# A change to a kernel

A Trainium2 kernel in Tile. Each change is traced through the code before it is run; then its result is given, and at the end why.

## The inputs

From the reference program:

~~~python
D_MODEL = 1024
BATCH = 1
SEQ = 512
DEPTH = 1
DEC_BATCH = 1
DEC_SEQ = 512
PAST_LEN = 128
PLE_DIM = 256
M_HEADS = 4
M_QK = 128
M_V = 256
M_CHUNK = 64
M_CONV = 5
A_HEADS = 8
A_NOPE = 128
A_ROPE = 64
A_V = 128
Q_LORA = 256
KV_LORA = 256
ROPE_THETA = 10000.0
Q_BLOCK = 128
D_FF = -(-(8 * D_MODEL) // (3 * 256)) * 256
EPS = 1e-6
M_QK_W = 2 * M_HEADS * M_QK
M_V_W = M_HEADS * M_V
M_GATE_W = 4 * M_HEADS
MERGE_W = 2 * D_MODEL
IN_SIZES = (M_QK_W, M_V_W, M_V_W, M_GATE_W, Q_LORA, KV_LORA, A_ROPE, MERGE_W)
IN_W = M_QK_W + 2 * M_V_W + M_GATE_W + Q_LORA + KV_LORA + A_ROPE + MERGE_W
kernel_name = "hybrid_mlstm_mla_encoder"
_drawn_inputs = setup_inputs
def setup_inputs(seed: int = 0) -> dict:
    key = jax.random.key(seed)
    ks = jax.random.split(key, 32)
    def nrm(k, shape, scale):
        return jax.random.normal(k, shape, jnp.float32) * scale
    def gain(k, shape):
        return 1.0 + 0.05 * jax.random.normal(k, shape, jnp.float32)
    i_bias = nrm(ks[10], (DEPTH, 2 * M_HEADS), 0.1)
    f_bias = 3.0 + nrm(ks[11], (DEPTH, 2 * M_HEADS), 0.5)
    return {
        "x_prompt": nrm(ks[0], (BATCH, SEQ, D_MODEL), 1.0),
        "x_sample": nrm(ks[1], (DEC_BATCH, DEC_SEQ, D_MODEL), 1.0),
        "p_prompt": nrm(ks[2], (DEPTH, BATCH, SEQ, PLE_DIM), 1.0),
        "p_sample": nrm(ks[3], (DEPTH, DEC_BATCH, DEC_SEQ, PLE_DIM), 1.0),
        "g_mix": gain(ks[4], (DEPTH, D_MODEL)),
        "w_in": nrm(ks[5], (DEPTH, D_MODEL, IN_W), D_MODEL ** -0.5),
        "b_gate": jnp.concatenate([i_bias, f_bias], axis=-1),
        "conv_w": nrm(ks[6], (DEPTH, M_CONV, M_QK_W), M_CONV ** -0.5),
        "g_mhead": gain(ks[7], (DEPTH, M_V_W)),
        "w_mo": nrm(ks[8], (DEPTH, M_V_W, D_MODEL), M_V_W ** -0.5),
        "g_q": gain(ks[9], (DEPTH, Q_LORA)),
        "w_uq": nrm(ks[12], (DEPTH, Q_LORA, A_HEADS * (A_NOPE + A_ROPE)), Q_LORA ** -0.5),
        "g_kv": gain(ks[13], (DEPTH, KV_LORA)),
        "w_ukv": nrm(ks[14], (DEPTH, KV_LORA, A_HEADS * (A_NOPE + A_V)), KV_LORA ** -0.5),
        "w_ao": nrm(ks[15], (DEPTH, A_HEADS * A_V, D_MODEL), (A_HEADS * A_V) ** -0.5),
        "w_out": nrm(ks[16], (DEPTH, D_MODEL, D_MODEL), D_MODEL ** -0.5),
        "g_ffn": gain(ks[17], (DEPTH, D_MODEL)),
        "w_gate": nrm(ks[18], (DEPTH, D_MODEL, D_FF), D_MODEL ** -0.5),
        "w_up": nrm(ks[19], (DEPTH, D_MODEL, D_FF), D_MODEL ** -0.5),
        "w_down": nrm(ks[20], (DEPTH, D_FF, D_MODEL), D_FF ** -0.5),
        "w_ple": nrm(ks[21], (DEPTH, PLE_DIM, D_MODEL), PLE_DIM ** -0.5),
        "w_ple_gate": nrm(ks[22], (DEPTH, D_MODEL, D_MODEL), D_MODEL ** -0.5),
        "g_final": gain(ks[23], (D_MODEL,)),
    }
def setup_inputs(seed=0):
    import zlib
    import numpy as np
    out = dict(_drawn_inputs(seed))
    spreads = {}
    factors = {'g_mhead': 17.293, 'g_q': 8.0, 'g_kv': 8.0, 'g_ffn': 6.006}
    for name, (base, spread) in spreads.items():
        noise = np.random.default_rng([zlib.crc32(name.encode()), seed]).standard_normal(out[name].shape)
        drawn = base * np.exp(spread * noise) if base else spread * noise
        out[name] = __import__('jax').numpy.asarray(drawn.astype(out[name].dtype))
    for name, factor in factors.items():
        out[name] = (out[name] * factor).astype(out[name].dtype)
    return out
~~~

## The kernel

This version passes the check below. Parts that the changes do not touch are left out, as marked.

~~~python
from contextlib import ExitStack
import concourse.bass as bass
import concourse.tile as tile
from concourse import mybir
from concourse._compat import with_exitstack
F32 = mybir.dt.float32
F32R = mybir.dt.float32r
I32 = mybir.dt.int32
AF = mybir.ActivationFunctionType
ALU = mybir.AluOpType
PSUM = bass.MemoryType.PSUM
DRAM = bass.MemoryType.DRAM
P = 128
T = 512
NB = T // P
G = 2
D = 1024
KD = D // P
MH = 4
AH = 8
FF = 2816
NF = FF // P
EPS = 1e-6
NEG = -1.0e30
MAGIC = 0x5F3759DF
FF_PARTS = [8, 8, 6]
COLS = dict(
# ... lines 28 to 30 left out
NCOL = 80
# ... lines 32 to 51 left out
FWD_OFF = [0, 4, 7, 9]
BWD_OFF = [0, 1, 3, 6]
@with_exitstack
def encoder_kernel(ctx: ExitStack, tc: tile.TileContext, a):
# ... lines 56 to 58 left out
        def __init__(self, e):
            self.e = e
        def __getattr__(self, name):
            f = getattr(self.e, name)
            if not pinned[0]:
                return f
            def call(*args, **kw):
                r = f(*args, **kw)
                tc.keep_in_program_order(r)
                return r
            return call
    V, S, E, GP = (Engine(e) for e in (nc.vector, nc.scalar, nc.tensor, nc.gpsimd))
    cp = ctx.enter_context(tc.tile_pool(name="const", bufs=1))
    sm = ctx.enter_context(tc.tile_pool(name="sm", bufs=1))
    dr = ctx.enter_context(tc.tile_pool(name="dr", bufs=1, space=DRAM))
    ids = [0]
    def nm(s):
        ids[0] += 1
        return f"{s}_{ids[0]}"
    class Slots:
        def __init__(self, name, side=None, **bufs):
            self.ctx = ExitStack()
            self.pool = self.ctx.enter_context(tc.tile_pool(name=name, bufs=1, side=side, reuse_waits="tile"))
            self.bufs = bufs
        def __call__(self, tag, n, dt=F32, shape=(P, T)):
            return self.pool.tile(list(shape), dt, name=nm(n), tag=tag, bufs=self.bufs[tag])
        def close(self):
            self.ctx.close()
    WP = Slots("WP", wst=2, whi=2, wlo=2)
    EV = Slots("EV", ch=2, bk=2)
    class Banks:
        def __init__(self, name, bufs, tags):
            self.ctx = ExitStack()
            self.pool = self.ctx.enter_context(tc.tile_pool(name=name, bufs=1, space=PSUM, reuse_waits="tile"))
            self.bufs = bufs
            self.tags = {n: t for t, ns in tags.items() for n in ns.split()}
        def __call__(self, n):
            t = self.tags[n]
            return self.pool.tile([P, T], F32, name=nm(n), tag=t, bufs=self.bufs[t])
    pb = [None]
    def banks(name, bufs, **tags):
        if pb[0]:
            pb[0].ctx.close()
        pb[0] = Banks(name, bufs, tags) if name else None
    def bank(n="mm"):
        return pb[0](n)
    banks("P1", dict(mm=3, sc=2, tp=2, bc=1), mm="mm", sc="sT nm", tp="ssc tpc vtp ht", bc="rbc")
    cols = cp.tile([P, NCOL], F32, name="cols")
    nc.sync.dma_start(cols, a["cols"])
    ident = cp.tile([P, P], F32, name="ident")
    def col(name, i=0):
        o = COLS[name][0] + i
        return cols[:, o : o + 1]
    one = cp.tile([P, 1], F32, name="one")
    GP.memset(one, 1.0)
    onesr = cp.tile([P, P], F32R, name="onesr")
    GP.tensor_copy(out=onesr, in_=one.to_broadcast([P, P]))
    ones = onesr.bitcast(F32)
    first = cp.tile([P, 1], F32, name="first")
    S.activation(out=first, in_=one, func=AF.Copy, scale=one)
    rcol = [cp.tile([P, 2 * NB], F32, name=f"rcol{g}") for g in range(G)]
    hg = cp.tile([P, 8], F32, name="hg")
    V.tensor_scalar(out=hg, in0=cols[:, 24:32], scalar1=0.5, scalar2=None, op0=ALU.mult)
    def lo_of(out, src, hi, e=V):
        e.tensor_tensor(out=out, in0=src, in1=hi.bitcast(F32), op=ALU.subtract)
    def split(src, sl, tag, n, e=V):
        hi = sl(tag, n + "h", F32R)
        S.copy(hi, src)
        lo = sl(tag, n + "l", F32R)
        lo_of(lo, src, hi, e)
        return hi, lo
    def weight(src):
        n = src.shape[-1]
        st = WP("wst", "wst", F32, (P, 1024))
        nc.sync.dma_start(st[:, :n], src)
        hi = WP("whi", "whi", F32R, (P, 1024))
        S.copy(hi[:, :n], st[:, :n])
        lo = WP("wlo", "wlo", F32R, (P, 1024))
        lo_of(lo[:, :n], st[:, :n], hi[:, :n])
        return hi, lo
    last_mm = [None]
    def proj1(w, x, nk=KD, off=0, bn="mm", tok=slice(0, T), mid=None):
        whi, wlo = w
        bk = bank(bn)[:, tok]
        for k in range(nk):
            c = slice(off + k * P, off + (k + 1) * P)
            if mid and k == nk - 3:
                mid()
            hi, lo = (v[:, tok] for v in x[k])
            E.matmul(bk, whi[:, c], hi, start=k == 0, stop=False)
            E.matmul(bk, whi[:, c], lo, start=False, stop=False)
            last_mm[0] = E.matmul(bk, wlo[:, c], hi, start=False, stop=k == nk - 1)
        return bk
    def w8(name):
        return weight(a["w8"][W8[name]])
    def rsqrt(src, n, scale):
        w = 8 if n <= 8 else 32
        def tl(k, dt=F32, bufs=2):
            return sm.tile([P, w], dt, name=nm(k), tag=f"{k}{w}", bufs=1 if w != 8 or k in ("ri", "ru", "rv") else bufs)[:, :n]
# ... lines 158 to 177 left out
    def sumsq(pc, sqs, b0=0, nb=NB):
        for i in range(nb):
            for k, q in enumerate(sqs):
                E.matmul(
                    pc[:, 2 * i : 2 * i + 2], q[:, (b0 + i) * P : (b0 + i + 1) * P], ones[:, 0:2],
                    start=k == 0, stop=k == len(sqs) - 1,
                )
    def spread(r, diag, b0=0, nb=NB):
        rh = sm.tile([P, 8], F32R, name=nm("rh"), tag="rh", bufs=2)[:, 0 : 2 * nb]
        V.tensor_copy(out=rh, in_=r)
        rl = sm.tile([P, 8], F32, name=nm("rl"), tag="rl", bufs=2)[:, 0 : 2 * nb]
# ... lines 189 to 200 left out
    def spread_f32(r, b0=0, nb=NB, bn="rbc"):
        bc = bank(bn)
        for i in range(nb):
            E.matmul(
                bc[:, (b0 + i) * P : (b0 + i + 1) * P], r[:, 2 * i : 2 * i + 1].to_broadcast([P, P]), ident,
                start=True, stop=True,
            )
        return bc[:, b0 * P : (b0 + nb) * P]
    def rstd_bank(sqs, n, sl, keep=None, b0=0, nb=NB):
        pc = bank("ssc")
        sumsq(pc, sqs, b0, nb)
        r = rsqrt(pc[:, 0 : 2 * nb], 2 * nb, 1.0 / n)
        if keep is not None:
            V.tensor_copy(out=keep, in_=r)
        return spread(r, lambda: sl("tr", "diag", F32R), b0, nb)
    class SumSq:
        def __init__(self, sl, tag):
            self.sl, self.tag, self.sq = sl, tag, []
        def add(self, src, keep=False, tok=slice(0, T)):
            q = self.sl(self.tag, "sq")
            S.activation(out=q[:, tok], in_=src[:, tok], func=AF.Square)
            if self.sq and not keep:
                V.tensor_tensor(out=self.sq[0][:, tok], in0=self.sq[0][:, tok], in1=q[:, tok], op=ALU.add)
            else:
                self.sq.append(q)
        def rstd_bank(self, n, b0=0, nb=NB):
            return rstd_bank(self.sq, n, self.sl, None, b0, nb)
    def gsplit(src, gcol, sl, tag, n):
        hi = sl(tag, n + "h", F32R)
        S.activation(out=hi, in_=src, func=AF.Copy, scale=gcol)
        lo = sl(tag, n + "l", F32R)
        V.scalar_tensor_tensor(out=lo, in0=src, scalar=gcol, in1=hi.bitcast(F32), op0=ALU.mult, op1=ALU.subtract)
        return hi, lo
    LAT = Slots("LAT", "right", raw=8)
    H = Slots("H", h=32, rs=2)
    MC = Slots("MC", b1=2)
    X0 = Slots("X0", x=16, raw=2, tr=15)
    R = Slots("R", "right", r=12, tr=2)
    h, rs1 = [], []
    xs = [[X0("x", "x") for _ in range(KD)] for _ in range(G)]
    def norm_x(g):
        q = xs[g]
        for k in range(KD):
            S.activation(out=q[k], in_=q[k], func=AF.Square)
        for i, j in ((0, 1), (2, 3), (4, 5), (6, 7), (0, 2), (4, 6), (0, 4)):
            V.tensor_tensor(out=q[i], in0=q[i], in1=q[j], op=ALU.add)
        t = H("rs", "rs1")
        S.copy(t, rstd_bank(q[:1], D, X0, rcol[g]))
        rs1.append(t)
    def raw(bk, sl=LAT):
        t = sl("raw", "raw")
        S.copy(t, bk)
        return t
    def split_k(g, k):
        h[g].append(gsplit(xs[g][k], col("g_mix", k), H, "h", "h"))
# ... lines 256 to 273 left out
    def split_half(i, n):
        (hi, lo), c, st_ = parts[i], half[n], (wst, wq)[i]
        S.copy(hi[:, c], st_[:, c])
        lo_of(lo[:, c], st_[:, c], hi[:, c])
    def slices(bks, g, i, *ks):
        for k in ks:
            c = slice(k * P, (k + 1) * P)
            hi, lo = h[g][k]
            (whi, wlo), bk = parts[i], bks[i]
            E.matmul(bk, whi[:, c], hi, start=k == 0, stop=False)
            E.matmul(bk, whi[:, c], lo, start=False, stop=False)
            E.matmul(bk, wlo[:, c], hi, start=False, stop=k == KD - 1)
# ... lines 286 to 322 left out
    def hproj(w, g, out, bk=None):
        V.tensor_tensor(out=out, in0=rs1[g], in1=proj1(w, h[g]) if bk is None else bk, op=ALU.mult)
        return out
    gsd = [dr.tile([64, T], F32, name=f"gsd{g}") for g in range(G)]
    rid = [dr.tile([16, T], F32, name=f"rid{i}") for i in range(2)]
    lfd = dr.tile([16, T], F32, name="lfd")
# ... lines 329 to 342 left out
    nmd = dr.tile([64, T], F32, name="nmd")
    mcols = [MC.pool.tile([P, 5, NB, 2, 4], F32, name=f"mcols{g}") for g in range(G)]
    aug = MC.pool.tile([P, 2, NB, 2], F32, name="aug")
# ... lines 346 to 348 left out
    for d in range(2):
        m = MC.pool.tile([P, P], F32, name=f"mask{d}")
        nc.sync.dma_start(m, a["mask"][d])
        masks.append(m)
    def row(n):
        return R("r", n)[0:64]
    def dense(n):
        return R.pool.tile([P, 64], F32, name=n)
# ... lines 357 to 377 left out
    def flip(dst, src):
        V.tensor_copy(out=dst[0:32], in_=src[0:32])
        V.tensor_copy(out=dst[32:64], in_=src[32:64, ::-1])
# ... lines 381 to 389 left out
    A = [row(f"A{d}") for d in range(NB)]
    V.tensor_tensor(out=A[0], in0=ri, in1=b, op=ALU.subtract)
    M = row("M")
    mprev = sm.tile([64, 4], F32, name="mprev")
# ... lines 394 to 420 left out
    for d in range(NB + 1):
# ... lines 422 to 428 left out
        for g in range(G):
            V.tensor_copy(out=mcols[g][:, d], in_=t4[:, :, :, 4 * g : 4 * g + 4])
    M1 = Slots("M1", qk=8, tr=4, to=4, va=4, S=8)
    R.close()
    M2 = Slots("M2", w=1, ph=2, pl=2, hm=2)
    hzd = [[dr.tile([P, T], F32, name=f"hzd{g}_{c}") for c in range(8)] for g in range(G)]
    mst = [None] * MH
# ... lines 436 to 503 left out
    def mlstm_chain(hd, g):
# ... lines 505 to 507 left out
        ssq = sm.tile([P, NB], F32, name=nm("ssm"), tag="ssm", bufs=2)
        dn = sm.tile([P, 2 * NB], F32, name=nm("dn"), tag="dn", bufs=2)
        rc = sm.tile([P, 2 * NB], F32, name=nm("rc"), tag="rc", bufs=2)
        for d in range(2):
# ... lines 512 to 519 left out
            w = M2("w", "w", F32, (P, 10 * P))
            phi = M2("ph", "ph", F32R, (P, 10 * P))
            plo = M2("pl", "pl", F32R, (P, 10 * P))
            offs = FWD_OFF if d == 0 else BWD_OFF
            for j in range(NB):
# ... lines 525 to 542 left out
                for j in js:
                    n = offs[j] + (i - j if d == 0 else i)
                    pc = slice(n * P, (n + 1) * P)
                    terms += [
                        (phi[:, pc], va[g][0][:, j, :]), (phi[:, pc], va[g][1][:, j, :]), (plo[:, pc], va[g][0][:, j, :])
                    ]
                for n, (l, r) in enumerate(terms):
                    E.matmul(bk, l, r, start=n == 0, stop=n == len(terms) - 1)
                e = NB * d + i
                S.activation(out=dn[:, e : e + 1], in_=bk[:, 256:257], func=AF.Abs)
                V.tensor_scalar(
                    out=dn[:, e : e + 1], in0=dn[:, e : e + 1], scalar1=mcols[g][:, 4, i, d, hd : hd + 1],
                    scalar2=None, op0=ALU.max,
                )
                V.reciprocal(out=rc[:, e : e + 1], in_=dn[:, e : e + 1])
                if d == 0:
                    S.activation(out=hm[:, i, :], in_=bk[:, 0:256], func=AF.Copy, scale=rc[:, e : e + 1])
                else:
                    V.scalar_tensor_tensor(
                        out=hm[:, i, :], in0=bk[:, 0:256], scalar=rc[:, e : e + 1], in1=hm[:, i, :],
                        op0=ALU.mult, op1=ALU.add,
                    )
                    S.activation(out=bk[:, 0:256], in_=hm[:, i, :], func=AF.Square, accum_out=ssq[:, i : i + 1])
        rs = rsqrt(ssq, NB, 1.0 / 256)
        for i in range(NB):
            V.tensor_scalar(out=hm[:, i, :], in0=hm[:, i, :], scalar1=rs[:, i : i + 1], scalar2=None, op0=ALU.mult)
        for c in range(2):
            tp = bank("ht")
            for i in range(NB):
                E.transpose(tp[:, i * P : (i + 1) * P], hm[:, i, c * P : (c + 1) * P], ident)
            zt = EV("ch", "hz")
            V.tensor_tensor(out=zt, in0=to[g][c], in1=tp, op=ALU.mult)
            nc.sync.dma_start(hzd[g][2 * hd + c], zt)
    def lat_norms():
        pairs = [(n, gn, g) for n, gn in (("ckv", "g_kv"), ("cq", "g_q")) for g in range(G)]
        pc = bank("ssc")
        for j, (n, gn, g) in enumerate(pairs):
            sq = [M1("tr", "sq") for _ in range(2)]
            for i in range(2):
                S.activation(out=sq[i], in_=early[f"{n}{i}", g], func=AF.Square)
            GP.tensor_tensor(out=sq[0], in0=sq[0], in1=sq[1], op=ALU.add)
            sumsq(pc[:, 8 * j : 8 * j + 8], sq[:1])
        ro = sm.tile([P, 32], F32, name="ro")
        for j, (n, gn, g) in enumerate(pairs):
            c = slice(8 * j, 8 * j + 8)
            V.tensor_tensor(out=ro[:, c], in0=pc[:, c], in1=rcol[g], op=ALU.mult)
            V.tensor_tensor(out=ro[:, c], in0=ro[:, c], in1=rcol[g], op=ALU.mult)
        r = rsqrt(ro, 32, 1.0 / 256)
        for j, (n, gn, g) in enumerate(pairs):
            c = slice(8 * j, 8 * j + 8)
            V.scalar_tensor_tensor(
                out=r[:, c], in0=r[:, c], scalar=SCALE if n == "cq" else 1.0, in1=rcol[g], op0=ALU.mult, op1=ALU.mult
            )
            bc = spread(r[:, c], lambda: M1("tr", "diag", F32R))
            for i in range(2):
                t = early[f"{n}{i}", g]
                V.scalar_tensor_tensor(out=t, in0=t, scalar=col(gn, i), in1=bc, op0=ALU.mult, op1=ALU.mult)
    mlstm_proj(0)
    for hd in range(MH):
        for g in range(G):
            if (hd, g) == LATN:
                lat_norms()
            mlstm_chain(hd, g)
        if hd < MH - 1:
            mlstm_proj(hd + 1)
    tmd = [[dr.tile([P, T], F32, name=f"tmd{g}_{c}") for c in range(KD)] for g in range(G)]
    tad = [[dr.tile([P, T], F32, name=f"tad{g}_{c}") for c in range(KD)] for g in range(G)]
    def merge_gate(name, dst, c):
        w = w8(f"{name}{c}")
        for g in range(G):
            t = hproj(w, g, EV("bk", "tg"))
            S.activation(out=t, in_=t, func=AF.Tanh, scale=0.5)
            nc.sync.dma_start(dst[g][c], t)
    bulk = [(n, d, c) for c in range(KD) for n, d in (("gm", tmd), ("ga", tad))]
    for _ in range(BULK[0]):
        merge_gate(*bulk.pop(0))
    M2.close()
    M1.close()
    MC.close()
    banks("P2", dict(pj=2, sc=3, tp=2, av=1), pj="mm pj", sc="sc", tp="pt", av="av")
    Q = Slots("Q", vt=2, rb=1, qkv=12, qst=4, p=3, ph=1, pl=1)
    QL = Slots("QL", lat=16)
    lat = {}
    for n in ("cq", "ckv"):
        lat[n] = [[split(early[f"{n}{i}", g], QL, "lat", n) for i in range(2)] for g in range(G)]
    LAT.close()
    AX = Slots("AX", "right", rt=4)
    vd = [[dr.tile([NB, P, T], F32, name=f"vd{g}{i}") for i in range(2)] for g in range(G)]
    def v_proj(half):
        st = WP("wst", "wst", F32, (P, 1024))
        nc.sync.dma_start(st, a["wv"][half])
        w = [split(st[:, k * T : (k + 1) * T], H, "h", "wv") for k in range(2)]
        for g in range(G):
            for i in range(NB):
                bk = bank(("mm", "sc")[i % 2])
                for k in range(2):
                    whi, wlo = w[k]
                    hi, lo = (x[:, i * P : (i + 1) * P] for x in lat["ckv"][g][k])
                    E.matmul(bk, hi, whi, start=k == 0, stop=False)
                    E.matmul(bk, lo, whi, start=False, stop=False)
                    E.matmul(bk, hi, wlo, start=False, stop=k == 1)
                t = H("h", "vst")
                S.copy(t, bk)
                nc.sync.dma_start(vd[g][half][i], t)
    ozd = [[dr.tile([P, T], F32, name=f"ozd{g}_{c}") for c in range(AH)] for g in range(G)]
    rsd = [[dr.tile([NB, P], F32, name=f"rsd{g}_{c}") for c in range(AH)] for g in range(G)]
    cos = Q.pool.tile([P, T], F32, name="cos")
    nc.sync.dma_start(cos, a["cos"])
    sin = Q.pool.tile([P, T], F32, name="sin")
    nc.sync.dma_start(sin, a["sin"])
    def rope_steps(t, s):
        for i in range(2):
            f, o = slice(64 * i, 64 * i + 64), slice(64 - 64 * i, 128 - 64 * i)
            yield V.tensor_tensor(out=s[o], in0=t[f], in1=sin[f], op=ALU.mult)
        yield V.tensor_tensor(out=t, in0=t, in1=cos, op=ALU.mult)
        yield V.tensor_tensor(out=t, in0=t, in1=s, op=ALU.add)
    kst = []
    for g in range(G):
        gs = AX("rt", "gs")
        for i in range(4):
            nc.sync.dma_start(gs[32 * i : 32 * i + 32], gsd[g][32 * (i // 2) : 32 * (i // 2) + 32])
        for _ in rope_steps(gs, AX("rt", "rs")):
            pass
        kh = Q.pool.tile([P, T], F32R, name=f"kh{g}")
        kl = Q.pool.tile([P, T], F32R, name=f"kl{g}")
        S.copy(kh, gs)
        lo_of(kl, gs, kh)
        kst.append((kh, kl))
    halves_ = [(hd, g) for hd in range(AH) for g in range(G)]
    NU = len(halves_)
    was, wload, qn, kn, vn, vts, rots, rsteps, qst, att = ({} for _ in range(10))
    def wa_load(hd):
        wload[hd] = WP("wst", "wst", F32, (P, 1024))
        nc.sync.dma_start(wload[hd][:, 0:768], a["wa"][hd])
    QK, RO = slice(256, 768), slice(0, 256)
    def wa_hi(hd, c):
        if hd not in was:
            was[hd] = [WP(n, n, F32R, (P, 1024)) for n in ("whi", "wlo")]
        S.copy(was[hd][0][:, c], wload[hd][:, c])
    def wa_lo(hd, c):
        hi, lo = was[hd]
        lo_of(lo[:, c], wload[hd][:, c], hi[:, c])
    def wa_split(hd, c):
        wa_hi(hd, c)
        wa_lo(hd, c)
    def rot_proj(m, g):
        t, w = AX("rt", "rp"), AX("rt", "rs")
        S.copy(t, proj1(was[max(2 * m - 1, 0)], lat["cq"][g], 2, 0, "pj"))
        rots[m, g] = (t, w)
        rsteps[m, g] = rope_steps(t, w)
    def rot(m, g, n):
        for _ in range(n):
            next(rsteps[m, g])
    def rot_hi(m, g):
        t, w = rots[m, g]
        S.copy(w.bitcast(F32R), t)
    def rot_lo(m, g):
        t, w = rots[m, g]
        V.tensor_tensor(out=t.bitcast(F32R), in0=t, in1=w, op=ALU.subtract)
    def rot_put(m, g):
        t, w = rots[m, g]
        qst[m, g] = [Q("qst", "qs", F32R) for _ in range(2)]
        for i, st in enumerate(qst[m, g]):
            for b in range(4):
                f = 32 * i + 64 * (b // 2)
                nc.sync.dma_start(st.bitcast(F32)[32 * b : 32 * b + 32], (w, t)[b % 2][f : f + 32])
    def proj_hi(to, u, n, off):
        hd, g = halves_[u]
        bk = proj1(was[hd], lat[n][g], 2, off, "pj")
        hi = Q("qkv", "qh", F32R)
        S.copy(hi, bk)
        to[u] = (hi, Q("qkv", "ql", F32R), bk)
    def proj_lo(to, u):
        hi, lo, bk = to[u]
        lo_of(lo, bk, hi)
    def v_load(u):
        hd, g = halves_[u]
        vt = vts[u] = Q("vt", "avt")
        c = hd % 4 * P
        nc.sync.dma_start(vt.rearrange("p (a b) -> p a b", a=NB), vd[g][hd // 4].rearrange("a p c -> p a c")[:, :, c : c + P])
    def v_split(u):
        vn[u] = [Q("qkv", n, F32R) for n in ("vh", "vl")]
        S.copy(vn[u][0], vts[u])
        lo_of(vn[u][1], vts[u], vn[u][0], V if u == NU - 1 else GP)
    def score(u, i):
        hd, g = halves_[u]
        if i == 0:
            att[u] = dict(
                mx=sm.tile([P, NB], F32, name=nm("mx"), tag="mx", bufs=2),
                den=sm.tile([P, NB], F32, name=nm("den"), tag="den", bufs=2),
                rc=sm.tile([P, NB], F32, name=nm("rc4"), tag="rc4", bufs=2),
                bk={}, p={}, tp={},
            )
        x, c, q2 = att[u], slice(i * P, (i + 1) * P), qst[hd // 2, g][hd % 2]
        bk = x["bk"][i] = bank("sc")
        E.matmul(bk, qn[u][0][:, c], kn[u][0], start=True, stop=False)
        E.matmul(bk, qn[u][0][:, c], kn[u][1], start=False, stop=False)
        E.matmul(bk, q2[:, c], kst[g][0], start=False, stop=False)
        E.matmul(bk, q2[:, c], kst[g][1], start=False, stop=False)
        E.matmul(bk, qn[u][1][:, c], kn[u][0], start=False, stop=True)
        V.tensor_reduce(out=x["mx"][:, i : i + 1], in_=bk, axis=mybir.AxisListType.X, op=ALU.max, negate=True)
    def expo(u, i):
        x = att[u]
        p = x["p"][i] = Q("p", "p")
        S.activation(
            out=p, in_=x["bk"][i], func=AF.Exp, bias=x["mx"][:, i : i + 1], accum_out=x["den"][:, i : i + 1]
        )
    def even(u, i):
        x = att[u]
        V.reciprocal(out=x["rc"][:, i : i + 1], in_=x["den"][:, i : i + 1])
        S.activation(out=x["p"][i], in_=x["p"][i], func=AF.Copy, scale=x["rc"][:, i : i + 1])
    def turn(u, i):
        x = att[u]
        if i == 0:
            x["ph"] = Q("ph", "aph", F32R, (P, NB, T))
            x["pl"] = Q("pl", "apl", F32R, (P, NB, T))
        tp = bank("pt")
        for j in range(NB):
            E.transpose(tp[:, j * P : (j + 1) * P], x["p"][i][:, j * P : (j + 1) * P], ident)
        x["tp"][i] = tp.rearrange("p (a b) -> p a b", a=NB)
        S.copy(x["ph"][:, :, i * P : (i + 1) * P], x["tp"][i])
    def turn_lo(u, i):
        x, c = att[u], slice(i * P, (i + 1) * P)
        lo_of(x["pl"][:, :, c], x["tp"][i], x["ph"][:, :, c])
    def sums_row(u):
        hd, g = halves_[u]
        x = att[u]
        tp = bank("pt")
        E.transpose(tp[0:NB, 0:P], x["rc"], ident)
        rb = x["rb"] = Q("rb", "rb")
        S.copy(rb[0:NB, 0:P], tp[0:NB, 0:P])
        GP.dma_start(rsd[g][hd], rb[0:NB, 0:P])
        GP.dma_start(rb, rsd[g][hd].rearrange("a p -> (a p)")[None, :].to_broadcast([P, T]))
    def weigh(u):
        x, (vh, vl) = att[u], vn[u]
        ob = x["ob"] = bank("av")
        for j in range(NB):
            c = slice(j * P, (j + 1) * P)
            E.matmul(ob, vh[:, c], x["ph"][:, j], start=j == 0, stop=False)
            E.matmul(ob, vl[:, c], x["ph"][:, j], start=False, stop=False)
        for j in range(NB):
            E.matmul(ob, vh[:, j * P : (j + 1) * P], x["pl"][:, j], start=False, stop=j == NB - 1)
    def weighed(u):
        hd, g = halves_[u]
        x = att[u]
        o = EV("ch", "oz")
        if u >= EVEN:
            S.copy(o, x["ob"])
        else:
            V.tensor_tensor(out=o, in0=x["ob"], in1=x["rb"], op=ALU.mult)
        GP.dma_start(ozd[g][hd], o)
    def load(src, sl=EV, tag="bk", n="ld"):
        t = sl(tag, n)
        nc.sync.dma_start(t, src)
        return t
    late = {}
    NAMES = ("P1", "P2", "P7", "P6", "P5", "Q4", "P3")
    def op(name, n, dt):
        return (H if name in ("P1", "P2", "P7", "P6") else late["OP"])("h", n, dt)
    class Ops:
        def __init__(self, raw, tmp, sums):
            self.raw, self.tmp, self.sums = raw, tmp, sums
            self.r, self.t, self.x = {}, {}, {}
        def get(self, n, k):
            if (n, k) not in self.r:
                self.r[n, k] = self.raw({"a": 0, "b": 1, "c": 0, "d": 1}[n], k + 4 * (n in "cd"))
            return self.r[n, k]
        def part(self, name, k):
# ... lines 811 to 813 left out
            if name == "P7":
                t = self.t[k] = self.tmp() or self.get("b", k)
                add(out=t, in0=self.get("b", k), in1=self.get("d", k), op=ALU.subtract)
            elif name == "P6":
                t = self.t[k]
                add(out=t, in0=t, in1=self.get("a", k), op=ALU.subtract)
            elif name == "P5":
                t = self.get("a", k)
                add(out=t, in0=t, in1=self.get("b", k), op=ALU.subtract)
            elif k in self.t:
                t = self.t[k]
                add(out=t, in0=t, in1=self.get("c", k), op=ALU.add)
# ... lines 826 to 830 left out
        def need(self, name, ks=range(4)):
            x = self.x.setdefault(name, [])
            for k in ks:
                if len(x) == k:
                    src = self.part(name, k)
                    hi = op(name, "xh", F32R)
                    S.copy(hi, src)
                    lo = op(name, "xl", F32R)
                    lo_of(lo, src, hi)
                    x.append((hi, lo))
    wpn, wsn = [0], [0]
    def wpair():
        sl, tag = ((WP, "whi"), (WP, "wlo"), (WX, "wp"), (WP, "whi"), (WP, "wlo"))[wpn[0] % 5]
        wpn[0] += 1
        return sl(tag, "wp", F32R, (P, 1024))
    def wsplit(src):
        n, t = src.shape[-1], wpair()
        hi, lo = t[:, 0:n], t[:, n : 2 * n]
        S.copy(hi, src)
        lo_of(lo, src, hi)
        return hi, lo
    class Seven:
        def __init__(self, srcs, kh, ops, out, adds=None):
            n = kh * P
            self.adds = adds or GP
            st = []
            for sl, src in zip((WP, WX) if wsn[0] % 4 < 2 else (WX, WP), srcs):
                t = sl("wst", "wst", F32, (P, 1024))
                S.dma_start(t[:, : 2 * n], src)
                st += [t[:, 0:n], t[:, n : 2 * n]]
            wsn[0] += 1
            self.st, self.n, self.kh, self.ops, self.out = st, n, kh, ops, out
            self.bk, self.w = {}, {}
        def weights(self, name):
            n, (a11, a12, a21, a22) = self.n, self.st
            if name == "P1":
                src = a11
            elif name == "P2":
                src = a12
            elif name == "P7":
                src = WX("s3", "s3")[:, :n]
                self.adds.tensor_tensor(out=src, in0=a11, in1=a21, op=ALU.add)
                self.adds.tensor_tensor(out=a21, in0=a21, in1=a22, op=ALU.add)
            elif name == "P6":
                self.adds.tensor_tensor(out=a11, in0=a11, in1=a21, op=ALU.add)
                src = a11
            elif name == "P5":
                src = a21
            elif name == "Q4":
                src = a22
            else:
# ... lines 882 to 903 left out
    def chain(quads, head=False, look=4):
# ... lines 905 to 913 left out
        for i in range(1 if head else 0, len(quads)):
            for n in ends.get(i, full):
                if n[0] != "+":
                    order.append((i, n))
                elif i + 1 < len(quads):
                    order.append((i + 1, n[1:]))
        made = {}
        def make(i):
            if i not in made:
                made[i] = quads[i][1]()
# ... lines 924 to 931 left out
        def out(name, bk):
            if name in ("P1", "P6", "P5"):
                t = late["OP"]("ev", "u")
                S.copy(t, bk["b1"])
                keep[name] = t
            if name in ("P2", "P5", "Q4"):
                t = keep[{"P2": "P1", "P5": "P5", "Q4": "P6"}[name]]
                b = bk["b0" if name == "P2" else "b2"]
                V.tensor_tensor(out=t, in0=b, in1=t, op=ALU.add if name == "P2" else ALU.subtract)
                put({"P2": (0, 0), "P5": (1, 1), "Q4": (1, 0)}[name], t)
            if name == "P3":
                put((0, 1), bk["b1"])
        return out
    evn = [0]
    def ev4(n):
        evn[0] += 1
        return EV(("ch", "bk")[evn[0] % 2], n)
    def load4(src):
        t = ev4("ld")
        nc.sync.dma_start(t, src)
        return t
    stage = [(H, "rs"), (H, "rs"), (EV, "bk"), (EV, "bk")]
    raws = [0]
    def hraw(g, k):
        raws[0] += 1
        return load(hzd[g][k], *stage[raws[0] % 4])
    hops = Ops(hraw, None, lambda n: V)
    hops.tmp = lambda: None
    z1d = [[dr.tile([P, T], F32, name=f"z1d{g}_{c}") for c in range(KD)] for g in range(G)]
    def put_z(c):
        def put(at, t):
            cc, g = c + 4 * at[0], at[1]
            m = load4(tmd[g][cc])
            V.scalar_tensor_tensor(out=m, in0=m, scalar=1.0, in1=t, op0=ALU.add, op1=ALU.mult)
            nc.sync.dma_start(z1d[g][cc], m)
        return put
    def pair(kind, c, ops, put):
        e = V if (kind, c) in (("mo", 0), ("mo", 3), ("ao", 0)) else GP
        srcs = [a["w8"][W8[f"{kind}{i}"]] for i in (c, c + 4)]
        return ops, lambda: Seven(srcs, 4, ops, outputs(put), e)
# ... lines 972 to 990 left out
    v_proj(1)
    wa_load(1)
    hlo, evened = {}, set()
    def hop_load(k):
        for x in "acbd":
            hops.get(x, k)
    def hop_hi(n, src):
        hi, lo = op(n, "xh", F32R), op(n, "xl", F32R)
        S.copy(hi, src)
        hops.x.setdefault(n, []).append((hi, lo))
        hlo[n] = (lo, src, hi)
    def hop_lo(n):
        lo_of(*hlo[n])
    hop_load(0)
    v_load(0)
    pinned[0] = True
    for u in range(NU + 1):
        now, then, nxt, last = u < NU, u > 0, u + 1 < NU, u == NU - 1
        m, r = u // 4, u % 4
        more = m < 3
        todo_ = {}
        def fill(slot):
            for f, *args in todo_.get(slot, ()):
                f(*args)
        if now and r == 0:
            p7 = [None]
            def p7_sum():
                p7[0] = hops.part("P7", m)
            todo_ = {
                "a": [(p7_sum,)],
                "mid": [(hop_hi, "P1", hops.part("P1", m)), (hop_hi, "P2", hops.part("P2", m))],
                "d": [(hop_lo, "P1")],
                "e": [(hop_lo, "P2")],
                "late": [(lambda: hop_hi("P7", p7[0]),)],
                "f": [(hop_lo, "P7")],
            }
            if more:
                todo_["mid"].insert(0, (wa_hi, 2 * m + 1, RO))
                todo_["d"].insert(0, (wa_lo, 2 * m + 1, RO))
                todo_["end"] = [(rot_proj, m + 1, 0)]
                if m == 0:
                    todo_["late"].append((wa_hi, 1, QK))
                    todo_["f"].append((wa_lo, 1, QK))
        if more and r == 1:
            todo_ = {
                "a": [(rot, m + 1, 0, 1)],
                "b": [(rot, m + 1, 0, 1)],
                "c": [(rot, m + 1, 0, 1)],
                "d": [(rot, m + 1, 0, 1)],
                "late": [(rot_hi, m + 1, 0), (wa_hi, 2 * m + 2, QK)],
                "f": [(wa_lo, 2 * m + 2, QK)],
                "end": [(rot_proj, m + 1, 1)],
            }
        if more and r == 2:
            todo_ = {
                "a": [(rot_lo, m + 1, 0)],
                "b": [(rot, m + 1, 1, 1)],
                "c": [(rot, m + 1, 1, 1)],
                "d": [(rot, m + 1, 1, 2)],
                "late": [(rot_hi, m + 1, 1)],
                "end": [(rot_put, m + 1, 0)],
            }
        if (more and r == 3) or (m == 3 and r == 1):
            p6 = [None]
            def p6_sum():
                p6[0] = hops.part("P6", m)
            def p6_lo():
                hop_lo("P6")
                if m < 3:
                    hop_load(m + 1)
            todo_ = {"a": [(p6_sum,)], "mid": [(lambda: hop_hi("P6", p6[0]),)], "d": [(p6_lo,)]}
            if more:
                todo_["b"] = [(rot_lo, m + 1, 1)]
                todo_["late"] = [(wa_hi, 2 * m + 3, QK)]
                todo_["f"] = [(wa_lo, 2 * m + 3, QK)]
                todo_["end"] = [(rot_put, m + 1, 1)]
        def odd(v, i):
            if EVEN <= v < NU and (v, i) not in evened:
                evened.add((v, i))
                even(v, i)
        if now:
            score(u, 0)
        if then:
            odd(u - 1, 3)
        fill("a")
        if now:
            expo(u, 0)
            score(u, 1)
        if nxt and more and r in (0, 2):
            wa_load(2 * m + 2 + r // 2)
        fill("b")
        if then:
            turn(u - 1, 3)
        odd(u, 0)
        if now:
            expo(u, 1)
        if then:
            if u - 1 < EVEN:
                V.reciprocal(out=att[u - 1]["rc"], in_=att[u - 1]["den"])
            turn_lo(u - 1, 3)
        fill("c")
        if nxt:
            proj_hi(kn, u + 1, "ckv", 512)
            proj_lo(kn, u + 1)
            v_load(u + 1)
        if then and u - 1 < EVEN:
            sums_row(u - 1)
        odd(u, 1)
        fill("mid")
        fill("d")
        if last:
            score(u, 2)
        if then:
            weigh(u - 1)
        if last:
            expo(u, 2)
            weighed(u - 1)
            v_split(u)
            score(u, 3)
            odd(u, 2)
            for i in range(NB - 1):
                turn(u, i)
                if i == 0:
                    expo(u, 3)
                    odd(u, 3)
                turn_lo(u, i)
        elif now:
            v_split(u)
            turn(u, 0)
            turn_lo(u, 0)
            score(u, 2)
            turn(u, 1)
            expo(u, 2)
            turn_lo(u, 1)
            odd(u, 2)
            fill("e")
            proj_hi(qn, u + 1, "cq", 256)
            fill("late")
            score(u, 3)
            proj_lo(qn, u + 1)
            turn(u, 2)
            expo(u, 3)
            turn_lo(u, 2)
            if then:
                weighed(u - 1)
            fill("f")
            fill("end")
        else:
            weighed(u - 1)
        if u == 12:
            AX.close()
            WX = Slots("WX", "right", wst=2, s3=2, wp=1)
        if u == NU - 2:
            QL.close()
            X2 = Slots("X2", "right", x=16)
    pinned[0] = False
    hops.r, hops.t, hops.sums = {}, {}, lambda n: GP
    hops.raw = lambda g, k: load(hzd[g][k], X2, "x")
    Q.close()
    late["OP"] = Slots("OP", h=24, sg=4, ev=8)
    yr = [[None] * KD for _ in range(G)]
    banks("PF", dict(b1=3, b0=2, b2=2, sp=1), b0="b0", b1="b1", b2="b2", sp="sp")
    def put_y(c):
        def put(at, t):
            cc, g = c + 4 * at[0], at[1]
            z = load4(z1d[g][cc])
            y = load(tad[g][cc], late["OP"] if c == 0 else X2, "sg" if c == 0 else "x")
            V.scalar_tensor_tensor(out=y, in0=y, scalar=1.0, in1=t, op0=ALU.add, op1=ALU.mult)
            V.tensor_tensor(out=y, in0=y, in1=z, op=ALU.add)
            yr[g][cc] = y
        return put
    oops = Ops(lambda g, k: load(ozd[g][k], X2, "x"), lambda: late["OP"]("ev", "t"), lambda n: V)
    chain(
        [pair("mo", c, hops, put_z(c)) for c in range(4)] + [pair("ao", c, oops, put_y(c)) for c in range(4)],
    )
    y = [[None] * KD for _ in range(G)]
    for g in range(G):
        for k in (0, 4, 1, 5, 2, 6, 3, 7):
            t = yr[g][k]
            hi = H("h", "yh", F32R)
            S.activation(out=hi, in_=t, func=AF.Copy, scale=0.5)
            lo = H("h", "yl", F32R)
            V.scalar_tensor_tensor(out=lo, in0=t, scalar=0.5, in1=hi.bitcast(F32), op0=ALU.mult, op1=ALU.subtract)
            y[g][k] = (hi, lo)
    OP = late["OP"]
    banks("P3", dict(mm=5, tp=1, bc=2), mm="mm", tp="ssc", bc="rbc")
    class Sl:
        def __call__(self, tag, n, dt=F32, shape=(P, T)):
            return OP("ev" if tag in ("ch", "tr") else "h", n, dt, shape)
    sl = Sl()
    x2 = [[None] * KD for _ in range(G)]
    ss = [SumSq(sl, "tr") for _ in range(G)]
    pc, r2, rs2 = {}, {}, {}
    def sums(g, b0=0, nb=NB):
        pc[g] = bank("ssc")
        sumsq(pc[g], ss[g].sq, b0, nb)
    def inv(g, nb=NB):
        r2[g] = rsqrt(pc[g][:, 0 : 2 * nb], 2 * nb, 1.0 / D)
    def hn(g, k):
        t = OP("h", "hn")
        V.scalar_tensor_tensor(out=t, in0=x2[g][k], scalar=col("g_ffn", k), in1=rs2[g], op0=ALU.mult, op1=ALU.mult)
        return t
    h2 = Ops(hn, lambda: OP("ev", "t"), lambda n: V)
    def spread2(g):
        rs2[g] = spread_f32(r2[g])
    def out_proj(g, c, w, mid=None):
        bk = proj1(w, y[g], mid=mid)
        x = load(a[f"x{g}"][c], X2, "x", "x2")
        V.tensor_tensor(out=x, in0=x, in1=bk, op=ALU.add)
        x2[g][c] = x
        ss[g].add(x)
# ... lines 1202 to 1205 left out
    for c in range(KD):
# ... lines 1207 to 1215 left out
        if c == 3:
            pp = [[split(load(a[f"p{g}"][k], OP, "ev"), OP, "h", "pl") for k in range(2)] for g in range(G)]
        if c == 5:
            st = [load(a["wple"][i // 2][:, i % 2 * T : i % 2 * T + T], OP, "ev") for i in range(4)]
            wpn[0] = 2
            wple.append(wsplit(st[0]))
    emd = [[dr.tile([P, T], F32, name=f"emd{g}_{c}") for c in range(KD)] for g in range(G)]
    todo = [(c, g) for c in range(KD) for g in range(G)]
    emn = [0]
    def em_tile():
        sl_, tag = ((OP, "sg"), (EV, "ch"), (OP, "sg"), (EV, "bk"))[emn[0] % 4]
        emn[0] += 1
        return sl_(tag, "em")
    def emb(n):
        for _ in range(n):
            c, g = todo.pop(0)
            while len(wple) < min(4, c // 2 + 2):
                i = len(wple)
                wple.append(wsplit(st[i]))
            t = em_tile()
            S.copy(t, proj1(wple[c // 2], pp[g], 2, (c % 2) * 256))
            nc.sync.dma_start(emd[g][c], t)
# ... lines 1238 to 1255 left out
    def sg_tile():
        sl_, tag = ((H, "rs"), (OP, "sg"), (EV, "ch"), (OP, "sg"), (EV, "bk"))[sgn[0] % 5]
        sgn[0] += 1
        return sl_(tag, "sg")
    def gate_up(f1, f2):
        sg, ac = {}, {}
        g_ = V if f2 == NF - 1 else GP
        def gate(at, t):
            sg[at] = sg_tile()
            S.activation(out=sg[at], in_=t, func=AF.Silu)
        def up(at, t):
# ... lines 1267 to 1269 left out
            if len(ac) == 4:
# ... lines 1271 to 1276 left out
                for n, t_ in zip(NAMES, (a_, c_, t3, t2, t1, t4, d_)):
                    actd[f1, n] = dr.tile([P, T], F32, name=nm("actd"))
                    (GP if f2 == NF - 1 else nc.sync).dma_start(actd[f1, n], t_)
        def make(kind, put):
            e = V if f1 == 0 or f2 == NF - 1 else GP
            return h2, lambda: Seven([a["w8"][W8[f"{kind}{f}"]] for f in (f1, f2)], 4, h2, outputs(put), e)
        return [make("fg", gate), make("fu", up)]
    class Loaded:
        def __init__(self, f0, nk):
            self.f0, self.nk, self.x = f0, nk, {}
        def need(self, name):
            if name not in self.x:
                self.x[name] = []
                for j in range(self.nk):
                    src = load(actd[self.f0 + j, name], OP, "ev")
                    hi = op(name, "xh", F32R)
                    S.copy(hi, src)
                    lo = op(name, "xl", F32R)
                    lo_of(lo, src, hi)
                    self.x[name].append((hi, lo))
    def add_to(c1, c2):
        def put(to, b, op=ALU.add):
            V.tensor_tensor(out=to, in0=to, in1=b, op=op)
        def out(name, bk):
            if name == "P1":
                put(x2[0][c1], bk["b1"])
            elif name == "P2":
                put(x2[0][c1], bk["b0"])
            elif name == "P6":
                put(x2[0][c2], bk["b1"], ALU.subtract)
            elif name == "P5":
                put(x2[1][c2], bk["b1"], ALU.subtract)
                put(x2[1][c2], bk["b2"])
            elif name == "Q4":
                put(x2[0][c2], bk["b2"])
            elif name == "P3":
                put(x2[1][c1], bk["b1"])
        return out
    def down(pi, f0, nk):
        ld = Loaded(f0, nk)
        return [
            (
                ld,
                lambda c=c: Seven(
                    [a[f"wd{pi}"][c], a[f"wd{pi}"][c + 1]], nk, ld, add_to(c, c + 1), V if c in (0, KD - 2) else GP
                ),
            )
            for c in range(0, KD, 2)
        ]
# ... lines 1326 to 1341 left out
    def halves(c):
        st = (WP, WX)[c % 2]("wst", "wst", F32, (P, 1024))
        nc.sync.dma_start(st, a["w8"][W8[f"pg{c}"]])
        return [wsplit(st[:, j * T : (j + 1) * T]) for j in range(2)]
    def proj2(ws, x, tok=slice(0, T), mid=None):
        bk = bank()[:, tok]
        for k in range(KD):
            if mid and k == 6:
                mid()
            whi, wlo = ws[k // 4]
            c = slice(k % 4 * P, k % 4 * P + P)
            hi, lo = (v[:, tok] for v in x[k])
            E.matmul(bk, whi[:, c], hi, start=k == 0, stop=False)
            E.matmul(bk, whi[:, c], lo, start=False, stop=False)
            E.matmul(bk, wlo[:, c], hi, start=False, stop=k == KD - 1)
        return bk
    def embed(c, g, bk, tok=slice(0, T), bp=None, keep=False):
        bp = load(emd[g][c], OP, "h") if bp is None else bp
        t, x = sl("h", "pt")[:, tok], x2[g][c][:, tok]
        S.activation(out=t, in_=bk, func=AF.Tanh, scale=0.5)
        V.scalar_tensor_tensor(out=t, in0=t, scalar=1.0, in1=bp[:, tok], op0=ALU.add, op1=ALU.mult)
        V.scalar_tensor_tensor(out=x, in0=t, scalar=0.5, in1=x, op0=ALU.mult, op1=ALU.add)
        ss[g].add(x2[g][c], keep, tok)
    def finish(g, cs, b0=0, nb=NB):
        tok, n = slice(b0 * P, (b0 + nb) * P), nb * P
        per = T // n
# ... lines 1368 to 1379 left out
    def scaled(g, cs, b0, nb):
        n = nb * P
        xg = WP("wst", "xg", F32, (P, 1024))[:, 0 : len(cs) * n]
        for i, c in enumerate(cs):
            S.activation(
                out=xg[:, i * n : (i + 1) * n], in_=x2[g][c][:, b0 * P : b0 * P + n], func=AF.Copy,
                scale=col("g_final", c),
            )
        return xg
    def last_out(g, cs, xg, b0, nb):
        n, k = nb * P, len(cs)
        tok = slice(b0 * P, b0 * P + n)
        x3_ = xg.rearrange("p (c t) -> p c t", c=k)
        V.tensor_tensor(out=x3_, in0=x3_, in1=rs2[g][:, None, :].to_broadcast([P, k, n]), op=ALU.mult)
        nc.sync.dma_start(a[f"out{g}"][cs[0] : cs[0] + k][:, :, tok].rearrange("c p t -> p c t"), x3_)
    def spread3(g, b0=0, nb=NB):
        rs2[g] = spread_f32(r2[g], b0, nb)
# ... lines 1397 to 1403 left out
    pinned[0] = True
    last, cs = None, list(range(LEAD, KD - 2))
    for s, c in enumerate(cs):
        nxt = halves(c + 1)
        bk = proj2(w, x3[1], mid=(lambda: sums(0)) if s == 0 else (lambda: spread3(0)) if s == 1 else None)
        if s == 0:
            inv(0)
        if last:
            embed(*last)
        if s >= 2:
            finish(0, [2 * s - 4, 2 * s - 3])
        last = (c, 1, bk)
        w = nxt
    ws = [w, halves(KD - 1)]
# ... lines 1418 to 1420 left out
    bk = [proj2(ws[0], x3[1], toks[0])]
    embed(*last)
    finish(0, [4, 5])
    bk.append(proj2(ws[1], x3[1], toks[0]))
# ... lines 1425 to 1455 left out
LEAD = 2
SCALE = (128 + 64) ** -0.5
WARM = 9
LATN = (3, 0)
BULK = [10, 6]
EVEN = 14
# ... lines 1462 to 1465 left out
    def chunked(w):
        k, n = w.shape
        return np.ascontiguousarray(w.reshape(k // P, P, n // P, P).transpose(2, 1, 0, 3)).reshape(n // P, P, k)
    def tr(x):
        return np.ascontiguousarray(x.T).reshape(-1, P, T)
# ... lines 1471 to 1505 left out
    def put(name, v):
        o, n = COLS[name]
        cols[:, o : o + n] = v
# ... lines 1509 to 1527 left out
def kernel(**inputs):
# ... lines 1529 to 1533 left out
    a = {k: nc.dram_tensor(k, v.shape, F32, kind="ExternalInput").ap() for k, v in arrays.items()}
    for g in range(G):
        a[f"out{g}"] = nc.dram_tensor(f"out{g}", (KD, P, T), F32, kind="ExternalOutput").ap()
# ... lines 1537 to 1541 left out
~~~

## The check

Each version is built for the chip and then run in the instruction-level simulator with its race detector on. The run must end, and the outputs must be finite and agree with the reference within bounds. A version can fail by a data race, a semaphore race, a deadlock, NaN or inf, wrong values, a read of memory that it has not written, or a refusal by the build. The simulator fills memory that was never written with NaN and refuses most reads of bytes that still belong to an earlier tile. Tile gives a tile its slot at its first write; tiles of one tag take their slots in the order in which the code first writes them, while other ready work may be reordered; a deadlock over slots is found when the kernel is built.

## Change 1, to the kernel above

~~~diff
--- before.py
+++ after.py
@@ -620,7 +620,7 @@
     M1.close()
     MC.close()
     banks("P2", dict(pj=2, sc=3, tp=2, av=1), pj="mm pj", sc="sc", tp="pt", av="av")
-    Q = Slots("Q", vt=2, rb=1, qkv=12, qst=4, p=3, ph=1, pl=1)
+    Q = Slots("Q", vt=2, rb=1, qkv=12, qst=4, p=4, ph=1, pl=1)
     QL = Slots("QL", lat=16)
     lat = {}
     for n in ("cq", "ckv"):
@@ -1068,6 +1068,26 @@
             if EVEN <= v < NU and (v, i) not in evened:
                 evened.add((v, i))
                 even(v, i)
+        if last:
+            for i in range(NB - 1):
+                score(u, i)
+                if i == 0:
+                    odd(u - 1, 3)
+                expo(u, i)
+                odd(u, i)
+                if i == 1:
+                    turn(u - 1, 3)
+                    turn_lo(u - 1, 3)
+                    v_split(u)
+            score(u, 3)
+            expo(u, 3)
+            odd(u, 3)
+            weigh(u - 1)
+            weighed(u - 1)
+            for i in range(NB - 1):
+                turn(u, i)
+                turn_lo(u, i)
+            continue
         if now:
             score(u, 0)
         if then:
@@ -1098,23 +1118,9 @@
         odd(u, 1)
         fill("mid")
         fill("d")
-        if last:
-            score(u, 2)
         if then:
             weigh(u - 1)
-        if last:
-            expo(u, 2)
-            weighed(u - 1)
-            v_split(u)
-            score(u, 3)
-            odd(u, 2)
-            for i in range(NB - 1):
-                turn(u, i)
-                if i == 0:
-                    expo(u, 3)
-                    odd(u, 3)
-                turn_lo(u, i)
-        elif now:
+        if now:
             v_split(u)
             turn(u, 0)
             turn_lo(u, 0)
~~~

### Trace

1. The diff, hunk by hunk.
 - Hunk 1: pool `Q`, tag `p`, goes from 3 to 4 slots of [128, 512] fp32 (2048 bytes per partition each).
 - Hunk 2: for `last` (u = 15, with NU = 8 × 2 = 16) a new block issues score, expo, odd, turn, v_split, weigh and weighed, then `continue`. Among the tags it touches are PSUM `sc`, `tp`, `av`, SBUF `p`, `qkv`, `ph`, `pl`, and EV `ch`.
 - Hunk 3: the two old `if last:` parts go, and `elif now` becomes `if now`.

2. What does `continue` skip at u = 15? There m = 3 and r = 3, so `more = m < 3` is false. The r == 0, 1 and 2 branches do not apply, and `(m == 3 and r == 1)` is false, so `todo_` is empty and every `fill` does nothing. `nxt = u + 1 < NU` is false, so no projection or load is skipped. `u - 1 = 14 < EVEN` is false, so no sums row. The pool moves at `u == 12` and `u == NU - 2` (14) fall in other trips. Nothing needed is lost.

3. The last trip by hand.
 - i = 0: score(15,0), odd(14,3), expo(15,0), odd(15,0).
 - i = 1: score(15,1), expo(15,1), odd(15,1), turn(14,3), turn_lo(14,3), v_split(15).
 - i = 2: score, expo, odd of (15,2).
 - Then score, expo, odd of (15,3), weigh(14), weighed(14), and turn/turn_lo(15,0..2).
 - Trip u = 16 does turn(15,3), turn_lo(15,3), weigh(15) and, by the `else`, weighed(15).
 All four columns of units 14 and 15 are evened before their turns, and `evened` stops a second scaling.

4. Can the new order wait for a slot that only a later instruction frees? `p` has four slots and each unit writes four tiles, so expo(15,i) takes the slot of (14,i). turn(14,0..2) were issued at u = 14, and turn(14,3) at i = 1, ahead of expo(15,3). No cycle.

5. `ph` and `pl` have one slot each. Unit 15's tiles are first written in `turn(15,0)` and `turn_lo(15,0)`, after weigh(14), their last reader. `av` is taken by weigh(14) after weighed(13) at u = 14, and by weigh(15) after weighed(14). Both close.

6. `qkv` has 12 slots, in pairs: kn14, vn13, qn14, kn15, vn14, qn15, then vn15. vn15 finds a free pair: vn13 was last read by weigh(13) and kn14 by score(14,3), both at u = 14. Moving v_split(15) ahead of weigh(14) does not touch vn14. `vts[15]` was loaded at u = 14. Closed.

7. PSUM: `sc` has three banks and every score is followed by its expo, so banks return. `tp` has two, each read by `S.copy` and `lo_of` before the second next turn. No tag changes there; 2 + 3 + 2 + 1 = 8 banks. Engines stay legal: `v_split(15)` uses `V` for its lo, and no GpSimd operand lies in PSUM.

8. Does the wider `p` fit in SBUF? The fullest point is between u = 12 and u = 14: `AX.close()` and `WX = Slots("WX", "right", wst=2, s3=2, wp=1)` run at u = 12, while `QL.close()` comes only at `u == NU - 2`. Bytes per partition:
 - WP: 6 × 4096 = 24576.
 - EV: 4 × 2048 = 8192.
 - H: (32 + 2) × 2048 = 69632.
 - QL: 16 × 2048 = 32768.
 - WX: 2 × 4096 + 2 × 2048 + 4096 = 16384.
 - Q tagged, new: (2 + 1 + 12 + 4 + 4) × 2048 = 47104, plus `ph` and `pl` at 4 × 512 × 4 = 8192 each, 16384.
 - Q untagged: cos, sin, kh0, kl0, kh1, kl1 = 6 × 2048 = 12288.
 Q comes to 75776, and the sum to 227328 bytes, exactly 222 KiB.

9. The Trainium skill's page on SBUF gives 224 KiB (229376 bytes) active per partition on trn2, and about 208 KiB after a descriptor scratch. The passing code already holds 225280 bytes in these pools at this point, so the scratch cannot be taken in full from this build's budget. The hardware size of 229376 is then the most generous limit. It leaves 2048 bytes for `const` and `sm`.

10. `const`, never closed before this: cols 80 × 4 = 320, ident 512, onesr 512, rcol 2 × 32 = 64, hg 32, and `one` and `first` at 4 each (32 each with slots padded to 32 bytes). That is 1448 unpadded or 1504 padded. What remains is 600 or 544 bytes.

11. `sm`, also open throughout:
 - rh 64 and rl 64.
 - mprev 16 (32 padded).
 - ssm 2 × 16 (64 padded).
 - dn 64, rc 64, ro 128.
 - mx, den and rc4 at 2 × 16 each, 96 (192 padded).
 This is 528 unpadded or 672 padded, before any tile of `rsqrt`.
 Padded, 227328 + 1504 + 672 = 229504, already 128 bytes over 229376.
 Unpadded, 227328 + 1448 + 528 = 229304, leaving 72 bytes.

12. Could the unpadded count still fit? `rsqrt` is partly left out, but its `tl` makes tiles `[P, w]` with `w = 32` for n = 32, and `lat_norms` calls `rsqrt(ro, 32, 1.0 / 256)`, then writes its result. One such tile is 128 bytes, more than 72; the names `ri`, `ru`, `rv` show several tiles. So the count is over in both readings. In the version before, one `p` tile fewer gives 2048 bytes more, and the same lists fit, which agrees with its passing.

13. Could pools at this point be smaller than counted? Each `Slots` call passes `bufs=self.bufs[tag]`, and all the tags named are used: `rs` by `norm_x` and `stage`, `wp` by `wpair`, `s3` by P7's weights. Q closes only after the loop, H stays in use, QL is still open. WX sits on the right side against the left stack, so the two ends meet with no room.

14. The rewritten last trip holds up in data, slots and order; its riskiest access, expo(15,3) writing the slot of p(14,3), is closed by turn(14,3) at i = 1. The deciding fault is the one extra 2 KiB tile: with WX and QL open together the sum passes 224 KiB on every schedule. The forecast is that the build refuses for lack of SBUF space before anything runs. The residual doubt is how the builder sizes a pool.

Verdict before the run: the build refuses it (chance of passing: 10 in 100).

### Result

The version was refused by the build.

~~~text
ValueError: Not enough space for pool "QL" with 32 kb per partition, max_allocated=0 in MemoryType.SB. There was 30 kb per partition left
  Pool allocated at kernel.py:81
  line 1544, in kernel: encoder_kernel(tc, a)
~~~

## Trying a fix

Steps 8 and 14 found the overflow from `p=4`; the message shows it earlier, at `QL`: 32 kb wanted, 30 left, while `LAT` still holds the 16 KiB later given to `WX`. To keep `p=4`, another `Q` tag must yield 2 KiB: `vt`, by loading after `v_split(u)`.

~~~diff
--- before.py
+++ after.py
@@ -621,5 +621,5 @@
     MC.close()
     banks("P2", dict(pj=2, sc=3, tp=2, av=1), pj="mm pj", sc="sc", tp="pt", av="av")
-    Q = Slots("Q", vt=2, rb=1, qkv=12, qst=4, p=4, ph=1, pl=1)
+    Q = Slots("Q", vt=1, rb=1, qkv=12, qst=4, p=4, ph=1, pl=1)
     QL = Slots("QL", lat=16)
     lat = {}
@@ -1113,5 +1113,4 @@
             proj_hi(kn, u + 1, "ckv", 512)
             proj_lo(kn, u + 1)
-            v_load(u + 1)
         if then and u - 1 < EVEN:
             sums_row(u - 1)
@@ -1123,4 +1122,5 @@
         if now:
             v_split(u)
+            v_load(u + 1)
             turn(u, 0)
             turn_lo(u, 0)
~~~

Pool `Q` returns to the size that passed, so `QL`, `WX` and `X2` should fit as before. The new risk is the single `vt` slot: each load now waits for the preceding `v_split`, which is already issued, and unit 15 is loaded in trip 14 before its early split. That closes without a cycle. The last trip's new order remains untested by a build, which is the larger residual doubt. Chance of passing: 88 in 100.

The patched version passed the check.

The run confirms that the build accepts `vt=1` beside `p=4` and that the check passes; the patched version was not run on a chip. The patch cures the shortage and keeps the whole new last trip. It gives up holding two `vt` tiles at once, so a load can no longer overlap the preceding split. "another `Q` tag must yield" is too strong: the space need not come from `Q`. Moving `v_load` had no run of its own.

## Why change 1 failed

The rule that decides the case is that a new pool must fit in the space left by those open when it is created; the refusal itself states it. Before the change, `p=3` kept `Q` at 73728 bytes, and that was the whole protection: it left room for all sixteen `lat` tiles beside the pools already open.

The trace in hindsight. Step 8 decided it with the 2048-byte growth, supported by steps 9 to 12.

Step 8 is false in "The fullest point is between u = 12 and u = 14". The open pools are just as full when `QL` is opened, with `LAT` still open and `WX` not yet made. `LAT` and `WX` are both 16384 bytes, so the total is 227328 at both points. It would also stay there after `QL.close()`, since `X2` takes the same 32768 bytes. The sum that step 14 gives for `WX` and `QL` together holds, but the refusal comes earlier, while `QL` is opened beside `LAT`.

Step 12 rested on `rsqrt`, partly left out. The result settles the doubt over how pools are sized as far as this tile goes. The refused version could not test the slot and order findings of steps 3 to 7. The patched version keeps that last trip and passed.

To carry over. When a change adds a slot to a pool in a nearly full kernel, add up the open pools when that pool is created and at each later pool creation, including one about to close, such as `LAT` when `QL` is opened.
